# A change to a kernel

A Trainium2 kernel in raw Bass. Each change is traced through the code before it is run; then its result is given, and at the end why.

## The inputs

From the reference program:

~~~python
D_MODEL = 1024
BATCH = 1
SEQ = 1024
DEPTH = 1
DEC_BATCH = 8
DEC_SEQ = 4
PAST_LEN = 8192
PAGE_SIZE = 128
DN_HEADS = 4
DN_DK = 128
DN_DV = 128
DN_CONV = 4
DN_CHUNK = 64
GLA_HEADS = 4
GLA_DK = 64
GLA_DV = 128
GLA_GATE_RANK = 16
GLA_TAU = 16.0
GLA_CHUNK = 64
CONF_DIM = 512
CONF_WIDTH = 31
N_EXPERTS = 64
TOP_K = 8
N_GROUPS = 8
TOPK_GROUPS = 4
EXPERT_FF = 256
SHARED_FF = 256
ROUTE_SCALE = 2.5
MOE_BLOCK = 128
N_BRANCH = 3
BRANCH_DIM = 512
EPS = 1e-6
DN_QK = DN_HEADS * DN_DK
DN_V = DN_HEADS * DN_DV
DN_CONV_CH = 2 * DN_QK + DN_V
GLA_QK = GLA_HEADS * GLA_DK
GLA_V = GLA_HEADS * GLA_DV
IN_SIZES = (DN_CONV_CH, DN_V, DN_HEADS, DN_HEADS, GLA_QK, GLA_QK, GLA_V, GLA_V, GLA_GATE_RANK, 2 * CONF_DIM, N_BRANCH * D_MODEL)
IN_TOTAL = DN_CONV_CH + DN_V + 2 * DN_HEADS + 2 * GLA_QK + 2 * GLA_V + GLA_GATE_RANK + 2 * CONF_DIM + N_BRANCH * D_MODEL
kernel_name = "hybrid_deltanet_gla_conformer_moe_step"
F32 = jnp.float32
~~~

The reference program's inputs, by name, type and shape:

~~~text
x_prompt: float32 [1, 1024, 1024]
x_sample: float32 [8, 4, 1024]
state_delta: float32 [1, 8, 4, 128, 128]
state_delta_conv: float32 [1, 8, 3, 1536]
state_gla: float32 [1, 8, 4, 64, 128]
state_conv: float32 [1, 8, 30, 512]
c_prompt: float32 [1, 1024]
c_sample: float32 [8, 1024]
ada_w: float32 [1, 1024, 6144]
ada_b: float32 [1, 6144]
norm_mix_w: float32 [1, 1024]
w_in: float32 [1, 1024, 7704]
dn_conv_w: float32 [1, 4, 1536]
dn_A_log: float32 [1, 4]
dn_dt_bias: float32 [1, 4]
dn_norm_w: float32 [1, 128]
gla_gate_w: float32 [1, 16, 256]
gla_gate_b: float32 [1, 256]
gla_norm_w: float32 [1, 128]
conf_dw_w: float32 [1, 31, 512]
conf_dw_b: float32 [1, 512]
conf_ln_w: float32 [1, 512]
conf_ln_b: float32 [1, 512]
w_branch: float32 [1, 3, 512, 1024]
w_out: float32 [1, 1024, 1024]
norm_ffn_w: float32 [1, 1024]
router_w: float32 [1, 1024, 64]
router_bias: float32 [1, 64]
exp_w_gate: float32 [1, 64, 1024, 256]
exp_w_up: float32 [1, 64, 1024, 256]
exp_w_down: float32 [1, 64, 256, 1024]
sh_w_gate: float32 [1, 1024, 256]
sh_w_up: float32 [1, 1024, 256]
sh_w_down: float32 [1, 256, 1024]
final_norm_w: float32 [1024]
~~~

## The kernel

This version passes the check below. Parts that the changes do not touch are left out, as marked.

~~~python
from contextlib import ExitStack
import concourse.bass as bass
from concourse import mybir
F32 = mybir.dt.float32
ACT = mybir.ActivationFunctionType
ALU = mybir.AluOpType
AX = mybir.AxisListType
P = 128
D = 1024
KT = D // P
SEQ = 1024
SB, SL = 8, 4
NS = SB * SL
T = SEQ + NS
NCH = 3
CW = T // NCH
C = 128
NC = SEQ // C
H = 4
LEVELS = 7
DNK, DNC = 3, 12
GDK = 64
CFK, CFC = 30, 4
# ... lines 24 to 36 left out
class Area:
    def __init__(self, ap):
        self.ap, self.at, self.size = ap, 0, ap.shape[1]
    def take(self, *shape):
        n = 1
        for s in shape:
            n *= s
        piece = self.ap[:, self.at:self.at + n]
        self.at += n
        assert self.at <= self.size, (self.at, self.size)
        if len(shape) == 1:
            return piece
        names = "abcd"[:len(shape)]
        return piece.rearrange(f"p ({' '.join(names)}) -> p {' '.join(names)}", **dict(zip(names, shape)))
class Steps:
    def __init__(self, eng, sem):
        self.eng, self.sem, self.n, self.base = eng, sem, 0, 0
# ... lines 54 to 56 left out
    def end(self, count):
# ... lines 58 to 74 left out
def bcast(ap, *shape):
    return ap.to_broadcast([ap.shape[0], *shape])
# ... lines 77 to 87 left out
        self.work = self.big[:, 12 * T:12 * T + WORK]
# ... lines 89 to 94 left out
        self.inseq = sb("inseq", SB)
        self.carry = sb("carry", T)
        self.pick = sb("pick", 3 * H, P)
# ... lines 98 to 101 left out
        self.ps = ctx.enter_context(nc.psum_tensor("ps", [P, 8, 512], F32))
    def sem(self, name):
        self.sems.append(self.nc.alloc_semaphore(name))
        return self.sems[-1]
# ... lines 106 to 113 left out
    nc, a, ps = k.nc, k.a, k.ps
# ... lines 115 to 302 left out
        ins = pe.matmul(k.ps[32 * j:32 * j + 32, bank, :], k.cT[:, x, :], slot[:, j * 512:(j + 1) * 512],
                        start=(x == 0), stop=(x == KT - 1))
# ... lines 305 to 307 left out
        ins = pe.transpose(k.ps[:, bank, u * P:(u + 1) * P], k.mod_rows[:, u * P:(u + 1) * P], k.ident[:, :])
# ... lines 309 to 311 left out
    ins = v.tensor_tensor(m.rearrange("p (j u) s -> p j u s", u=4),
                          k.ps[:, bank, :].rearrange("p (u j s) -> p j u s", u=4, j=4)[:, :, :, 0:NSEQ],
                          bcast(k.prm[:, 16 * g:16 * g + 16].rearrange("p (j u) -> p j u", u=4).unsqueeze(3), 4, 4, NSEQ), ALU.add)
# ... lines 315 to 320 left out
def delta_project(k):
    nc, a, ps = k.nc, k.a, k.ps
# ... lines 323 to 337 left out
    before = spare.take(DNC, SB, DNK)
# ... lines 339 to 353 left out
    filled = [k.sem(f"qkv_filled{u}") for u in range(2)]
    emptied = [k.sem(f"qkv_emptied{u}") for u in range(2)]
    conv_done = [k.sem(f"qkv_conv_done{u}") for u in range(2)]
    silu_done, dstep, astep = k.sem("qkv_silu_done"), k.sem("qkv_dve_step"), k.sem("qkv_act_step")
    st_loaded, st_turned, st_copied = k.sem("dn_state_loaded"), k.sem("dn_state_turned"), k.sem("dn_state_copied")
    tails_turned, tails_copied = k.sem("dn_tails_turned"), k.sem("dn_tails_copied")
    stored, x_kept = k.sem("dn_conv_state_stored"), k.sem("dn_x_kept")
# ... lines 361 to 367 left out
        for at, c0, n in ((0, COL["ba"], 2 * H), (2 * H, COL["glr"], 16)):
# ... lines 369 to 376 left out
    with nc.Block() as block:
# ... lines 378 to 536 left out
        def _(v):
# ... lines 538 to 555 left out
            def conv(i):
                for u in range(2):
                    v.wait_ge(emptied[u], i + 2)
                    v.wait_ge(silu_done, i * 2 + (u + 1))
                    for tap in range(DNK + 1):
                        at = i * 2 + tap * DNC + u
# ... lines 562 to 623 left out
def delta_rule(k):
    nc, a, ps = k.nc, k.a, k.ps
    w = Area(k.work[:, k.work_after_qkv:])
    k.gla = k.xT
# ... lines 628 to 635 left out
    x, qe, eGr, S = hi.take(H, C), hi.take(H, C), hi.take(H, C), hi.take(H, C)
# ... lines 637 to 650 left out
    vexp = k.qkv[:, H, 0:SEQ]
# ... lines 652 to 658 left out
    s0_loaded, s_stored = k.sem("dr_s0_loaded"), k.sem("dr_state_stored")
    xs_filled, xs_done, os_filled, vexp_ready, ss_filled, ss_done = (
        k.sem("dr_sample_" + n) for n in ("x_filled", "x_done", "o_filled", "vexp_ready", "s_filled", "s_done"))
    NLV = LEVELS - 1
    SS_BANK = (3, 4, 5, 0)
    def tokens(i):
        return (C, LEVELS, slice(i * C, (i + 1) * C)) if i < NC else (NS, LS, slice(SEQ, T))
# ... lines 666 to 671 left out
    def fill_points():
        at = {}
# ... lines 674 to 693 left out
    with nc.Block() as block:
        @block.sync
        def _(sp):
# ... lines 697 to 705 left out
            for h in range(H):
                sp.dma_start(k.qkv[:, h, 0:SEQ].rearrange("p (b e) -> p b e", b=SB),
                             a["state_delta"][0, :, h].rearrange("b d e -> d b e")).then_inc(s0_loaded, 16)
# ... lines 709 to 714 left out
            for h in range(H):
                sp.wait_ge(ss_done, H + h + 1)
                sp.dma_start(a["sample_state_delta"][0, :, h].rearrange("b d e -> d b e"),
                             k.qkv[:, h, 0:SEQ].rearrange("p (b e) -> p b e", b=SB)).then_inc(s_stored, 16)
            sp.wait_ge(s_stored, 16 * 2 * H)
        @block.tensor
        def _(pe):
            fed = [0]
            def fill(to):
                while fed[0] < to:
                    u, j = divmod(fed[0], KT)
                    f, c = divmod(u, NCH)
                    if j == 0:
                        if c == 0:
                            pe.wait_ge(fill_loaded[f % 3], 16 * (f // 3 + 1))
                        if u >= 2:
                            pe.wait_ge(fill_drained, u - 1)
                    ins = pe.matmul(ps[:, F0 + u % 2, 0:CW], ring[:, f % 3, j, :], k.hT[:, j, c * CW:(c + 1) * CW],
                                    start=(j == 0), stop=(j == KT - 1))
                    if j == KT - 1:
                        ins.then_inc(fill_filled, 1)
                    fed[0] += 1
            for i in range(NC + 1):
                n, levels, cols = tokens(i)
# ... lines 739 to 763 left out
                pe.wait_ge(level_ready, LEVELS * i + 1)
# ... lines 765 to 770 left out
                for l in range(1, levels):
                    pe.wait_ge(level_ready, LEVELS * i + l + 1)
# ... lines 773 to 825 left out
            pe.wait_ge(s0_loaded, 16 * H)
            S0 = [k.qkv[:, h, 0:SEQ].rearrange("p (b e) -> p b e", b=SB) for h in range(H)]
# ... lines 828 to 848 left out
            pe.wait_ge(vexp_ready, 1)
# ... lines 850 to 860 left out
        def _(act):
            drained = [0]
            def drain(by):
                while (drained[0] + 1) * KT <= by:
                    u = drained[0]
                    f, c = divmod(u, NCH)
                    cs = slice(c * CW, (c + 1) * CW)
                    act.wait_ge(fill_filled, u + 1)
                    dst = k.gla[:, f, cs] if f < 8 else k.oT[:, 4 + f - 8, cs]
                    act.activation(dst, ps[:, F0 + u % 2, 0:CW], ACT.Copy, scale=GDK ** -0.5 if f < 2 else 1.0).then_inc(fill_drained, 1)
                    drained[0] += 1
            for i in range(NC + 1):
                n, levels, cols = tokens(i)
# ... lines 874 to 886 left out
                drain(filled_by[i, "products"])
                key_value(1)
                drain(filled_by[i, "turned1"])
                key_value(0)
                drain(filled_by[i, "first"])
                for l in range(1, levels):
                    for p in range(2):
                        act.wait_ge(left_filled, level_at(i, l, p))
                        act.activation(P1[0:n, 2 * p:2 * p + 2, 0:n], ps[0:n, 4 + p, 0:2 * n].rearrange("p (h n) -> p h n", h=2),
                                       ACT.Copy).then_inc(left_done, 1)
                    if l < levels - 1:
                        drain(filled_by[i, "levelxy", l])
                        for p in range(2):
                            act.wait_ge(inv_filled, inverse_at(i, l, p))
                            act.activation(XY[0:n, 2 * p:2 * p + 2, 0, 0:n], ps[0:n, 4 + p, 0:2 * n].rearrange("p (h n) -> p h n", h=2),
                                           ACT.Copy).then_inc(inv_done, 1)
                drain(filled_by[i, "levelx", levels - 1])
                for p in range(2):
# ... lines 905 to 911 left out
                    act.activation(nwT[:, 2 * p:2 * p + 2, 0:n], ps[:, 4 + p, 0:2 * n].rearrange("p (h n) -> p h n", h=2),
                                   ACT.Copy, scale=-1.0).then_inc(w_done, 1)
                if i == NC:
                    break
                drain(filled_by[i, "new"])
                for p in range(2):
                    act.wait_ge(o_filled, 2 * i + p + 1)
                    act.activation(k.qkv[:, 2 * H + 2 * p:2 * H + 2 * p + 2, cols],
                                   ps[:, 4 + p, 0:2 * C].rearrange("p (h n) -> p h n", h=2), ACT.Copy).then_inc(o_done, 1)
                drain(filled_by[i, "end"])
                if i == 0:
                    for h in range(H):
                        q = slice(h * NS, (h + 1) * NS)
                        act.activation(kdecq[q], k.kdec[0:NS, NC, h:h + 1], ACT.Copy).then_inc(columns_ready, 1)
                        act.activation(inq[q], k.inseq[0:NS, :], ACT.Copy).then_inc(columns_ready, 1)
            act.wait_ge(kq_filled, 1)
            act.wait_ge(columns_ready, 2 * H)
            act.activation(kdq, ps[:, 4, 256:256 + P], ACT.Copy, scale=kdecq).then_inc(kdq_done, 1)
# ... lines 930 to 933 left out
            drain(filled_by[NC, "new"])
            drain(filled_by[NC, "end"])
# ... lines 936 to 952 left out
        def _(v):
# ... lines 954 to 957 left out
            for i in range(NC + 1):
                n, levels, cols = tokens(i)
# ... lines 960 to 971 left out
                v.wait_ge(level_ready, LEVELS * i + 1)
                v.tensor_tensor(XY[0:n, :, 1, 0:n], bcast(eye.unsqueeze(1), H, n), lv[0][0:n, :, 0:n], ALU.subtract).then_inc(y0_done, 1)
# ... lines 974 to 977 left out
                if i < NC:
                    v.wait_ge(eg_done, i + 1)
                    v.tensor_tensor(qe[:, :, 0:n], k.qkv[:, 0:H, cols], eGr[:, :, 0:n], ALU.mult).then_inc(qe_done, 1)
# ... lines 981 to 988 left out
                for p in range(2):
                    v.wait_ge(x_filled, 2 * i + p + 1)
                    v.tensor_copy(x[:, 2 * p:2 * p + 2, :], head_bank(p, 0, C, C)).then_inc(x_done, 1)
# ... lines 992 to 1000 left out
            v.tensor_tensor(qex[:, :, :].rearrange("p h (b r) -> p h b r", b=SB)[:, :, :, 0:SL],
                            k.qkv[:, 0:H, SEQ:T].rearrange("p h (b l) -> p h b l", l=SL),
# ... lines 1003 to 1005 left out
            v.tensor_tensor(vexp.rearrange("p (b e) -> p b e", b=SB), bcast(ps[:, 0, 0:P].unsqueeze(1), SB, P),
                            bcast(inq.unsqueeze(2), SB, P), ALU.mult).then_inc(vexp_ready, 1)
            v.wait_ge(os_filled, 1)
            v.tensor_copy(osr, ps[:, 1, 0:P]).then_inc(os_copied, 1)
            for m in range(2 * H):
                half, h = divmod(m, H)
                v.wait_ge(ss_filled, m + 1)
                for b in range(4):
                    bb = 4 * half + b
                    S0 = k.qkv[:, h, bb * P:(bb + 1) * P]
                    ins = v.scalar_tensor_tensor(S0, S0, eGr[:, h, bb * SL + SL - 1:bb * SL + SL],
                                                 ps[:, SS_BANK[h], b * P:(b + 1) * P], ALU.mult, ALU.add)
                ins.then_inc(ss_done, 1)
# ... lines 1019 to 1025 stand in the diff
    nc, a, ps = k.nc, k.a, k.ps
    bcum = k.oT[:, 8:10, :]
    lg, ab = k.oT[:, 10, :], k.oT[:, 11, :]
    t = Area(k.oT[:, 10:12, :].rearrange("p a b -> p (a b)"))
    w = Area(k.work[:, 0:8 * T])
    pick_w, carry_w = Area(k.pick[:, :, :].rearrange("p a b -> p (a b)")), Area(k.carry[:, :])
    ring, gw = k.fill_ring, k.gla_gw
    late = Area(k.work[:, k.work_after_ring:])
    sig = late.take(2, CW)
    sq = Area(k.work[:, 0:8 * T]).take(H, T)
    E = [[w.take(LEVELS + 2, C) for _ in range(2)], [w.take(LEVELS + 2, C), pick_w.take(LEVELS + 2, C)]]
# ... lines 1037 to 1061 stand in the diff
    three = range(NCH)
    units = [("gates", 0, c) for c in three] + [("q", x, 0) for x in three] + [("z", 0, c) for c in three]
    units += [("sum", 0, c) for c in three] + [("gates", 1, c) for c in three] + [("z", 1, c) for c in three]
    units += [("spread", h, c) for h in range(H) for c in three]
    first_units = len(units)
    units += [("z", m, c) for m in (2, 3) for c in three]
    for j in range(CFC):
        for c in three:
            units += [("sig", j, c), ("glu", j, c)]
    SIZE = dict(gates=1, q=4, z=KT, sum=H, spread=1, sig=KT, glu=KT)
    steps = [(u, x) for u, (kind, y, _) in enumerate(units) for x in range(1 if (kind, y) == ("q", 2) else SIZE[kind])]
    ends = [max(n for n, (v, _) in enumerate(steps) if v == u) + 1 for u in range(len(units))]
    on_act = [kind in ("gates", "z", "sig") for kind, _, _ in units]
# ... lines 1075 to 1079 left out
    tile_of = {("z", m): m for m in range(H)}
    for j in range(CFC):
        tile_of["sig", j], tile_of["glu", j] = H + 2 * j, H + 2 * j + 1
    order = {x: u for u, x in enumerate(units)}
    def drains(kind, y=0, c=NCH - 1):
        return nth[order[kind, y, c]]
    last_unit = {tile_of[kind, y]: u for u, (kind, y, _) in enumerate(units) if (kind, y) in tile_of}
    points = {}
    at = first_steps
    for i in range(NC + 1):
# ... lines 1090 to 1098 stand in the diff
        @block.sync
        def _(sp):
# ... lines 1101 to 1119 stand in the diff
            done = [0]
            def fill(to):
                while done[0] < to:
                    u, x = steps[done[0]]
                    kind, y, c = units[u]
                    cs = slice(c * CW, (c + 1) * CW)
                    bank = F0 + u % 2
                    if x == 0:
                        if u >= 2:
                            pe.wait_ge(by_act if on_act[u - 2] else by_dve, nth[u - 2])
                        if kind in ("z", "sig", "glu") and c == 0:
                            f = tile_of[kind, y]
                            pe.wait_ge(k.fill_loaded[f % 3], k.fill_loads[f % 3] + 16 * (f // 3 + 1))
                        if kind == "spread":
                            pe.wait_ge(inverted, 1)
                    if kind == "gates":
                        pe.wait_ge(k.gw_loaded, 16)
                        ins = pe.matmul(ps[:, bank, 0:CW], gw[:, y, :], k.low[:, cs], start=True, stop=True)
                    elif kind == "q":
                        tt = 4 * y + x
                        n = P if tt < NC else NS
                        ins = pe.transpose(ps[0:H, bank, x * P:x * P + n], k.sum_q[0:n, tt, :], k.ident[0:n, 0:n])
                    elif kind == "sum":
                        pe.wait_ge(squared, x + 1)
                        ins = pe.matmul(ps[0:8, bank, 0:CW], k.unit8[:, x, :], sq[:, x, cs], start=(x == 0), stop=(x == H - 1))
                    elif kind == "spread":
                        ins = pe.matmul(ps[:, bank, 0:CW], k.pick8[:, y, :], fac[:, cs], start=True, stop=True)
                    else:
                        ins = pe.matmul(ps[:, bank, 0:CW], ring[:, tile_of[kind, y] % 3, x, :], k.hT[:, x, cs],
                                        start=(x == 0), stop=(x == KT - 1))
                    done[0] += 1
                    if done[0] == ends[u]:
                        ins.then_inc(filled, 1)
            fill(first_steps)
            for i in range(NC + 1):
                n, levels, _, cols = tokens(i)
                u = i % 2
                for p in range(2):
                    pe.wait_ge(kq_ready, 2 * i + p + 1)
                    pe.wait_ge(L_drained, 4 * i + 2 * p + 2)
                    for l in range(levels + 1):
                        for hh in range(2):
                            r = slice(64 * hh, 64 * hh + 64)
                            out = level_bank(hh, n)[:, l * n:(l + 1) * n]
                            if l < levels:
                                pe.matmul(out, Kf[p][r, l, 0:n], E[u][p][r, l, 0:n], start=True, stop=True)
                            else:
                                pe.matmul(out, k.gla[r, 2 + p, cols], k.gla[r, p, cols], start=True, stop=True).then_inc(L_filled, 1)
# ... lines 1168 to 1173 stand in the diff
                    for hh in range(2):
                        ins = pe.transpose(ps[0:n, B4, (1 + hh) * P:(2 + hh) * P], k.gla[:, 4 + 2 * p + hh, cols], k.ident[:, :])
# ... lines 1176 to 1183 stand in the diff
                    pe.wait_ge(at_ready, 4 * i + h + 1)
                    pe.matmul(ps[:, B4, h * C:(h + 1) * C], S[p][:, hh, :], E[u][p][:, LEVELS, :], start=True, stop=False)
                    ins = pe.matmul(ps[:, B4, h * C:(h + 1) * C], kdv[p][:, 1 + hh, :], AT[h][:, :], start=False, stop=True)
                ins.then_inc(O_filled, 1)
                for p in range(2):
                    ins = pe.matmul(ps[:, B5, p * 256:(p + 1) * 256], kdv[p][:, 0, :],
# ... lines 1190 to 1214 stand in the diff
            def drain(to):
                while done[0] < len(units) and ends[done[0]] <= to:
                    u = done[0]
                    kind, y, c = units[u]
                    cs = slice(c * CW, (c + 1) * CW)
                    done[0] += 1
                    if not on_act[u]:
                        continue
                    act.wait_ge(filled, u + 1)
                    src_ps = ps[:, F0 + u % 2, 0:CW]
                    if kind == "gates":
                        if y and c == 0:
                            act.wait_ge(bcum_done, 1)
                        act.activation(lg[:, cs], src_ps, ACT.Identity, bias=k.column("gla_gate_b", y)).then_inc(by_act, 1)
                        if c == NCH - 1:
                            act.wait_ge(lg_abs, y + 1)
                            act.activation(ab[:, :], ab[:, :], ACT.Exp, scale=-1.0).then_inc(astep, 1)
                            act.wait_ge(astep, y + 1)
                            act.activation(ab[:, :], ab[:, :], ACT.Ln, bias=1.0).then_inc(lg_ln, 1)
                    elif kind == "z":
                        act.activation(z[:, y, cs], src_ps, ACT.Silu).then_inc(by_act, 1)
                    else:
                        x = y * NCH + c
                        if x >= 2:
                            act.wait_ge(by_dve, drains("glu", (x - 2) // NCH, (x - 2) % NCH))
                        act.activation(sig[:, x % 2, :], src_ps, ACT.Sigmoid).then_inc(by_act, 1)
            def decays(i, p):
                n, u = tokens(i)[0], i % 2
                act.wait_ge(diff_ready, 2 * i + p + 1)
                act.activation(E[u][p][:, :, 0:n], E[u][p][:, :, 0:n], ACT.Abs).then_inc(astep, 1)
                act.wait_ge(astep, 2 * i + p + 3)
                act.activation(E[u][p][:, :, 0:n], E[u][p][:, :, 0:n], ACT.Exp, scale=-1.0).then_inc(exp_ready, 1)
            drain(ends[5])
            for h in range(H):
                act.activation(sq[:, h, :], src[:, h, :], ACT.Square).then_inc(squared, 1)
            drain(ends[order["gates", 1, NCH - 1]])
            act.wait_ge(by_dve, drains("sum"))
            act.activation(fac[0:8, :], fac[0:8, :], ACT.Sqrt).then_inc(rooted, 1)
            decays(0, 0)
            drain(first_steps)
# ... lines 1255 to 1285 stand in the diff
                n, levels, length, cols = tokens(i)
                b, e = bcum[:, p, cols], E[i % 2][p]
                g.wait_ge(bcum_done, p + 1)
                if i >= 2:
                    g.wait_ge(S_drained, i)
                elif i == 0:
                    g.wait_ge(by_dve, drains("sum"))
                for l in range(levels):
                    s = 1 << l
                    bb = b.rearrange("p (m r) -> p m r", r=2 * s)
                    g.tensor_tensor(e[:, l, 0:n].rearrange("p (m r) -> p m r", r=2 * s), bb,
                                    bcast(bb[:, :, s - 1:s], n // (2 * s), 2 * s), ALU.subtract)
                if n < C:
                    g.memset(e[:, levels:LEVELS, 0:n], 0.0)
                bb = b.rearrange("p (m r) -> p m r", r=length)
                g.tensor_copy(e[:, LEVELS + 1, 0:n], b)
                g.tensor_tensor(e[:, LEVELS, 0:n].rearrange("p (m r) -> p m r", r=length),
                                bcast(bb[:, :, length - 1:length], n // length, length), bb, ALU.subtract).then_inc(diff_ready, 1)
            def queries(i, p):
                n, _, _, cols = tokens(i)
                e = E[i % 2][p][:, 0:LEVELS, 0:n]
                g.wait_ge(kf_ready, 2 * i + p + 1)
                g.tensor_tensor(e, bcast(k.gla[:, p, cols].unsqueeze(1), LEVELS, n), e, ALU.mult).then_inc(kq_ready, 1)
            for i in range(NC + 1):
                for p in range(2):
# ... lines 1311 to 1319 stand in the diff
            done = [0]
            def drain(to):
                while done[0] < len(units) and ends[done[0]] <= to:
                    u = done[0]
                    kind, y, c = units[u]
                    cs = slice(c * CW, (c + 1) * CW)
                    done[0] += 1
                    if on_act[u]:
                        continue
                    bank = F0 + u % 2
                    v.wait_ge(filled, u + 1)
                    if kind == "q":
                        n = 4 * P if y < 2 else NS
                        v.tensor_scalar(fac[0:H, 4 * y * P:4 * y * P + n], ps[0:H, bank, 0:n], float(P) * EPS, None, ALU.mult)\
                         .then_inc(by_dve, 1)
                    elif kind == "sum":
                        if c == 0:
                            v.wait_ge(by_dve, drains("q", 2, 0))
                        v.scalar_tensor_tensor(fac[0:8, cs], ps[0:8, bank, 0:CW], 1.0 / P, fac[0:8, cs], ALU.mult, ALU.add)\
                         .then_inc(by_dve, 1)
                    elif kind == "spread":
                        v.scalar_tensor_tensor(src[:, y, cs], src[:, y, cs], weight, ps[:, bank, 0:CW], ALU.mult, ALU.mult).then_inc(by_dve, 1)
                    else:
                        if (y, c) == (0, 0):
                            v.wait_ge(by_dve, drains("spread", H - 1))
                            v.wait_ge(by_act, drains("z", 3))
                            for h in range(H):
# ... lines 1347 to 1353 stand in the diff
            def log_decay(u):
                v.wait_ge(by_act, drains("gates", u))
                v.scalar_tensor_tensor(ab[:, :], lg[:, :], -1.0, lg[:, :], ALU.mult, ALU.max).then_inc(lg_abs, 1)
                v.wait_ge(lg_ln, u + 1)
                st(v.scalar_tensor_tensor(ab[:, :], lg[:, :], 0.0, ab[:, :], ALU.min, ALU.subtract))
                st(v.tensor_scalar(ab[:, :], ab[:, :], 1.0 / 16.0, None, ALU.mult))
                v.tensor_tensor_scan(bcum[:, u, :], k.carry[:, :], ab[:, :], 0.0, ALU.mult, ALU.add).then_inc(bcum_done, 1)
            def keys(i, p):
                n, _, _, cols = tokens(i)
                e = E[i % 2][p]
                v.wait_ge(exp_ready, 2 * i + p + 1)
                if i:
                    v.wait_ge(T_filled, 2 * i - 1 + p)
                st(v.tensor_tensor(Kf[p][:, :, 0:n], bcast(k.gla[:, 2 + p, cols].unsqueeze(1), LEVELS + 1, n), e[:, 0:LEVELS + 1, 0:n], ALU.mult))
                v.tensor_tensor(e[:, LEVELS, 0:n], k.gla[:, p, cols], e[:, LEVELS + 1, 0:n], ALU.mult).then_inc(kf_ready, 1)
            def masked(i, h):
                n, levels, _, _ = tokens(i)
                return prod[h % 2].rearrange("p a b -> p (a b)")[:, 0:(levels + 1) * n].rearrange("p (l n) -> p l n", n=n)
            def mask(i, h):
                n, levels, _, _ = tokens(i)
                v.wait_ge(L_filled, 4 * i + h + 1)
                if 4 * i + h >= 2:
                    v.wait_ge(at_ready, 4 * i + h - 1)
                out, pr = level_bank(h, n), masked(i, h)
                o3 = out[:, 0:(levels + 1) * n].rearrange("p (l n) -> p l n", n=n)
                if levels == LEVELS:
                    v.tensor_tensor(pr[0:n], o3, k.pair[0:n, :, 0:n], ALU.mult).then_inc(L_drained, 1)
                else:
                    v.tensor_tensor(pr[0:n, 0:levels], o3[:, 0:levels], k.pair[0:n, 0:levels, 0:n], ALU.mult)
                    v.tensor_tensor(pr[0:n, levels], o3[:, levels], k.pair[0:n, LEVELS, 0:n], ALU.mult).then_inc(L_drained, 1)
            def gather(i, h):
                n = tokens(i)[0]
                v.wait_ge(L_drained, 4 * i + h + 3)
                v.tensor_reduce(AT[h][0:n, 0:n], masked(i, h)[0:n].rearrange("p l n -> p n l"), AX.X, ALU.add).then_inc(at_ready, 1)
            st(v.memset(fac[:, :], 1.0))
            drain(ends[5])
            v.sem_inc(L_drained, 2)
            log_decay(0)
            drain(ends[order["sum", 0, NCH - 1]])
# ... lines 1393 to 1398 stand in the diff
            drain(first_steps)
            for p in range(2):
                keys(0, p)
            for i in range(NC + 1):
                u = i % 2
                for p in range(2):
                    if p:
                        drain(points[i, "t0"])
# ... lines 1407 to 1419 stand in the diff
                        ins = v.scalar_tensor_tensor(S[p][r, hh, :], S[p][r, hh, :], E[u][p][r, LEVELS + 1, C - 1:C],
                                                     ps[r, B5, p * 256 + hh * P:p * 256 + (hh + 1) * P], ALU.mult, ALU.add)
# ... lines 1422 to 1446 stand in the diff
    return w.take(2, KT, P), w.take(2, 4, P), w
def conformer_and_merge(k):
    nc, a, ps = k.nc, k.a, k.ps
    w = Area(k.work[:, 0:8 * T])
    k.merged = w.take(KT, T)
    glu = glu_tiles(k)
    ring_g, ring_v, w = merge_rings(k)
    cs, before, taps = w.take(SB, CFK + SL), w.take(CFC, SB * CFK), w.take(CFK + 1, CFC)
    sig = [k.carry[:, 0:T], k.pick[:, :, :].rearrange("p a b -> p (a b)")[:, 0:T]]
    y = k.oT[:, 8:12, :]
    HR = SB // 2 * CFK
    staging = Area(k.oT[:, 8:12, :].rearrange("p a b -> p (a b)"))
    prev_in, taps_in = staging.take(2, CFC * P), staging.take(P)
    NTAP = (CFK + 1) * CFC
    src, gr = k.gla[:, 4:8, :], k.oT[:, 4:8, :]
# ... lines 1462 to 1478 left out
    filled, by_act, by_dve, dstep, stored = (k.sem("cm_" + x) for x in ("side_filled", "side_by_act", "side_by_dve", "dve_step", "stored"))
# ... lines 1480 to 1490 left out
    def drains(kind, x=0, c=NCH - 1):
        return nth[order[kind, x, c]]
    def bank_of(unit):
        return F0 + order[unit] % 2
    def load_item(sp, q):
# ... lines 1496 to 1500 left out
        else:
            sp.sem_inc(w_loaded[s], 16)
        sp.dma_start(ring_v[:, s], wb[n][:, :, m * P:(m + 1) * P]).then_inc(w_loaded[s], 16)
    with nc.Block() as block:
        @block.sync
        def _(sp):
# ... lines 1507 to 1512 left out
            sp.dma_start(a["sample_state_conv"][0, :, 0:CFK - SL, :], a["state_conv"][0, :, SL:CFK, :]).then_inc(stored, 16)
            for q in range(2, NI):
# ... lines 1515 to 1519 left out
                if q == 16:
                    sp.wait_ge(by_act, drains("tail", 1, 0))
                    sp.dma_start(a["prompt_state_conv"][0, 0], last[0:CFK, 0, :]).then_inc(tails_stored, 16)
                    for b in range(SB):
                        sp.dma_start(a["sample_state_conv"][0, b, CFK - SL:CFK, :], last[b * SL:(b + 1) * SL, 1, :]).then_inc(tails_stored, 16)
# ... lines 1525 to 1529 left out
            sp.wait_ge(stored, 16)
            sp.wait_ge(x_loaded, 16)
        @block.tensor
        def _(pe):
            def side(q):
                for unit in SIDE.get(q, ()):
# ... lines 1536 to 1539 left out
                    if u >= 2:
                        pe.wait_ge(by_act if on_act[u - 2] else by_dve, nth[u - 2])
# ... lines 1542 to 1556 left out
                    ins.then_inc(filled, 1)
# ... lines 1558 to 1592 left out
        def _(act):
            def sigmoid(q):
# ... lines 1595 to 1597 left out
                act.activation(chunks(sig[q % 2]), ps[:, 0:3, 0:CW], ACT.Sigmoid).then_inc(sig_done, 1)
            for h in range(H):
                act.activation(sq[:, h, :], src[:, h, :], ACT.Square).then_inc(squared, 1)
            for q in range(NI):
# ... lines 1602 to 1606 left out
                if q == 1:
                    act.wait_ge(by_dve, drains("sum"))
                    act.activation(fac[0:8, :], fac[0:8, :], ACT.Sqrt).then_inc(rooted, 1)
                if q == 12:
                    for x, n in enumerate((CFK, NS)):
                        act.wait_ge(filled, order["tail", x, 0] + 1)
                        act.activation(last[0:n, x, :], ps[0:n, bank_of(("tail", x, 0)), :], ACT.Copy).then_inc(by_act, 1)
# ... lines 1614 to 1617 left out
                if q == 14:
                    act.wait_ge(by_dve, drains("dev"))
# ... lines 1620 to 1626 left out
        def _(v):
            st = Steps(v, dstep)
            tap_at = [0]
            def merge(q):
# ... lines 1631 to 1634 left out
                if n == 0:
                    v.tensor_tensor(chunks(out), ps[:, 3:6, 0:CW], chunks(sg), ALU.mult).then_inc(v_drained, 1)
                    v.wait_ge(v_drained, q + 1)
                    v.sem_inc(item_done, 1)
# ... lines 1639 to 1666 left out
            def side(q):
                for unit in SIDE.get(q, ()):
# ... lines 1669 to 1673 left out
                    v.wait_ge(filled, order[unit] + 1)
# ... lines 1675 to 1682 left out
                    ins.then_inc(by_dve, 1)
# ... lines 1684 to 1689 left out
            for q in range(NI):
# ... lines 1691 to 1697 left out
                if q == 3:
                    v.wait_ge(by_dve, drains("spread", H - 1))
# ... lines 1700 to 1703 left out
                if q == 12:
                    v.wait_ge(by_dve, drains("mean"))
# ... lines 1706 to 1735 left out
def project_out(k):
    nc, a, ps = k.nc, k.a, k.ps
# ... lines 1738 to 1742 left out
    filled, drained, added = k.sem("po_filled"), k.sem("po_drained"), k.sem("po_samples_added")
    router_loaded, shared_loaded, eps_ready = k.sem("po_router_loaded"), k.sem("po_shared_loaded"), k.sem("po_eps_ready")
    squared, gathered, summed, rooted, turned, inverted, spread, normed, sampled, modulated, logits, dstep, stopped = (
        k.sem("po_" + x) for x in ("squared", "squares_added", "summed", "rooted", "turned", "inverted", "spread", "normed", "sampled",
# ... lines 1747 to 1750 left out
    with nc.Block() as block:
        @block.sync
        def _(sp):
            sp.dma_start(rw[:, :, :], a["router_w"][0].rearrange("(k p) e -> p k e", p=P)).then_inc(router_loaded, 16)
            sp.dma_start(k.brow[0:1, :], a["router_bias"]).then_inc(router_loaded, 16)
            for b in range(2, 4):
                sp.wait_ge(filled, 2 * (b - 1))
# ... lines 1758 to 1774 left out
        def _(pe):
            for m in range(KT):
# ... lines 1777 to 1784 left out
                ins.then_inc(filled, 1)
# ... lines 1786 to 1803 left out
            ins.then_inc(spread, 1)
# ... lines 1805 to 1883 left out
def route(k):
    nc, a, ps = k.nc, k.a, k.ps
# ... lines 1886 to 1890 left out
    grp, before = w.take(NT, NG), w.take(NG, NG)
# ... lines 1892 to 1904 left out
    sg, su, spread = tw.take(T), tw.take(T), tw.take(4, P)
# ... lines 1906 to 2168 left out
    nc, a, ps = k.nc, k.a, k.ps
# ... lines 2170 to 2413 left out
        self.spread = [late.take(KT, P), late.take(KT, NS), late.take(KT, P)]
        self.total, self.eps, self.warm = late.take(NT), late.take(1), late.take(1)
        self.loaded, self.stored = [k.sem(f"fi_loaded{t}") for t in range(NT)], [k.sem(f"fi_stored{u}") for u in range(3)]
# ... lines 2417 to 2445 left out
    ps = k.ps
# ... lines 2447 to 2465 left out
    ps = k.ps
# ... lines 2467 to 2482 left out
    ps = k.ps
    st = Steps(v, f.dstep)
# ... lines 2485 to 2546 left out
~~~

## The check

Each version is built for the chip and then run in the instruction-level simulator with its race detector on. The run must end, and the outputs must be finite and agree with the reference within bounds. A version can fail by a data race, a semaphore race, a deadlock, NaN or inf, wrong values, a read of memory that it has not written, or a refusal by the build. The simulator fills memory that was never written with NaN and refuses most reads of bytes that still belong to an earlier tile. The race detector takes semaphore waits and drains, with what follows from them, as order. Queue order serves between TensorE's matmuls and transposes, except in the row-tile case below; on another engine it does not order a compute instruction's write after an earlier compute instruction's read, whatever the distance. It also counts as data races, when nothing orders them, two engines on one PSUM bank and 32-partition quadrant, reads included; two matmuls from different row tiles of one tiling mode into one bank and quadrant; and two Pool instructions in which different Q7 cores both read or both write the same 16 partitions, the cores being counted from each operand's start partition. A wait on an engine's compute instruction covers its earlier compute instructions. Most reads of SBUF or PSUM bytes last written under another tensor's name are refused, padding included.

## Change 1, to the kernel above

~~~diff
--- before.py
+++ after.py
@@ -1019,7 +1019,8 @@
                 if m == H - 1:
                     v.wait_ge(ot_filled, 1)
                     v.tensor_copy(k.qkv[:, 2 * H:3 * H, SEQ:T], ps[:, 2, 0:P].rearrange("p (h n) -> p h n", h=H))
-GLA_FILL = (6, 6, 1, 6, 6, 1, 1)
+GLA_FILL = (6, 5, 1, 6, 5, 1, 1)
+GLA_SAMPLES = 3
 def glu_tiles(k):
     return k.work[:, 8 * T:8 * T + CFC * (CFK + T)].rearrange("p (j t) -> p j t", j=CFC)
 def gla_rule(k):
@@ -1037,25 +1038,25 @@
     Kf = [w.take(LEVELS + 1, C) for _ in range(2)]
     kdv = [(w, pick_w)[p].take(3, P) for p in range(2)]
     AT = [w.take(C) for _ in range(H)]
+    kexp = [Area(k.work[:, 8 * T - 2 * SB * P:8 * T]).take(2, SB, P)[:, p] for p in range(2)]
     fac = w.take(T)
     S = [carry_w.take(2, P) for _ in range(2)]
-    head_q, head_f = carry_w.take(H, NS), carry_w.take(H, NS)
+    pair_q = carry_w.take(2, SB, 2, SL)
     prod = [t.take(LEVELS + 1, C) for _ in range(2)]
     src, z = k.qkv[:, 2 * H:3 * H, :], k.oT[:, 0:H, :]
     glu = glu_tiles(k)
     win = a["w_in"][0].rearrange("(k p) n -> p k n", p=P)
     weight = k.column("dn_norm_w")
-    S0 = [k.gla[0:GDK, h, 0:SEQ].rearrange("p (b e) -> p b e", b=SB) for h in range(H)]
-    vexp = [x.rearrange("p a b -> p (a b)")[:, 0:SB * P] for x in (Kf[0], Kf[1], E[1][0], E[1][1])]
+    S0 = [Area(glu[:, 2:4, :].rearrange("p j t -> p (j t)")).take(2, SB, P)[:, p] for p in range(2)]
     B4, B5, F0 = 4, 5, 6
     L_filled, L_drained, T_filled, T_drained, O_filled, O_drained, S_filled, S_drained = (
         k.sem("gr_" + x) for x in ("levels_filled", "levels_drained", "turned_filled", "turned_drained",
                                    "out_filled", "out_drained", "state_filled", "state_drained"))
-    diff_ready, exp_ready, kf_ready, kq_ready, at_ready, vexp_ready, astep, stored, shifted = (
-        k.sem("gr_" + x) for x in ("diff_ready", "exp_ready", "kf_ready", "kq_ready", "at_ready", "vexp_ready", "act_step", "state_stored",
-                                   "head_rows_shifted"))
-    kdv_zeroed, gate_ahead = k.sem("gr_kdv_zeroed"), k.sem("gr_gate_loaded_ahead")
-    s0_loaded = [k.sem(f"gr_s0_loaded{h}") for h in range(H)]
+    diff_ready, exp_ready, kf_ready, kq_ready, at_ready, kexp_ready, astep, stored, pair_q_ready = (
+        k.sem("gr_" + x) for x in ("diff_ready", "exp_ready", "kf_ready", "kq_ready", "at_ready", "kexp_ready", "act_step", "state_stored",
+                                   "pair_q_ready"))
+    kexp_zeroed, gate_ahead = k.sem("gr_kexp_zeroed"), k.sem("gr_gate_loaded_ahead")
+    s0_loaded, s0_filled, s0_renewed, s0_stored = (k.sem("gr_s0_" + x) for x in ("loaded", "filled", "renewed", "stored"))
     lg_abs, lg_ln, bcum_done, squared, rooted, inverted, oa_done, dstep = (
         k.sem("gr_" + x) for x in ("lg_abs", "lg_ln", "bcum_done", "squared", "rooted", "inverted", "oa_done", "dve_step"))
     filled, by_act, by_dve = k.sem("gr_fill_filled"), k.sem("gr_fill_by_act"), k.sem("gr_fill_by_dve")
@@ -1090,9 +1091,15 @@
         for name, n in zip(("h0", "h1", "t0", "h2", "h3", "t1", "end"), GLA_FILL):
             at = min(at + n, len(steps))
             points[i, name] = at
+        if i == GLA_SAMPLES:
+            for m in range(SB):
+                at = min(at + 2, len(steps))
+                points[i, m] = at
+            points[i, "end"] = at
     points[NC, "end"] = len(steps)
     def tokens(i):
-        return (C, LEVELS, C, slice(i * C, (i + 1) * C)) if i < NC else (NS, 2, SL, slice(SEQ, T))
+        c = i - (i > GLA_SAMPLES)
+        return (NS, 2, SL, slice(SEQ, T)) if i == GLA_SAMPLES else (C, LEVELS, C, slice(c * C, (c + 1) * C))
     def level_bank(h, n):
         return ps[0:n, 2 * (h % 2):2 * (h % 2) + 2, :].rearrange("p a b -> p (a b)")
     with nc.Block() as block:
@@ -1101,19 +1108,24 @@
             for f in range(3, len(tiles)):
                 sp.wait_ge(filled, last_unit[f - 3] + 1)
                 sp.dma_start(ring[:, f % 3], win[:, :, tiles[f]:tiles[f] + P]).then_inc(k.fill_loaded[f % 3], 16)
+                if f == tile_of["sig", 1]:
+                    sp.wait_ge(by_dve, drains("glu", 0, 0))
+                    for h in range(H):
+                        r = slice(64 * (h % 2), 64 * (h % 2) + 64)
+                        sp.dma_start(S0[h // 2][r], a["state_gla"][0, :, h].rearrange("b d e -> d b e")).then_inc(s0_loaded, 16)
+                if f == tile_of["sig", 2]:
+                    sp.wait_ge(s0_renewed, SB)
+                    for h in range(H):
+                        r = slice(64 * (h % 2), 64 * (h % 2) + 64)
+                        sp.dma_start(a["sample_state_gla"][0, :, h].rearrange("b d e -> d b e"), S0[h // 2][r]).then_inc(s0_stored, 16)
             sp.wait_ge(filled, order["gates", 1, NCH - 1] + 1)
             sp.dma_start(merge_rings(k)[0][:, 0], win[:, :, COL["br"]:COL["br"] + P]).then_inc(gate_ahead, 16)
-            sp.wait_ge(L_filled, 4 * NC)
-            for h in range(H):
-                sp.dma_start(S0[h], a["state_gla"][0, :, h].rearrange("b d e -> d b e")).then_inc(s0_loaded[h], 16)
-            sp.wait_ge(S_drained, NC + 1)
+            sp.wait_ge(S_drained, NC + 2)
             for h in range(H):
                 r = slice(64 * (h % 2), 64 * (h % 2) + 64)
                 sp.dma_start(a["prompt_state_gla"][0, 0, h], S[h // 2][r, h % 2, :]).then_inc(stored, 16)
-            for h in range(H):
-                sp.wait_ge(S_drained, NC + 1 + 2 * (h + 1))
-                sp.dma_start(a["sample_state_gla"][0, :, h].rearrange("b d e -> d b e"), S0[h]).then_inc(stored, 16)
-            sp.wait_ge(stored, 16 * 2 * H)
+            sp.wait_ge(s0_stored, 16 * H)
+            sp.wait_ge(stored, 16 * H)
             sp.wait_ge(gate_ahead, 16)
         @block.tensor
         def _(pe):
@@ -1168,6 +1180,8 @@
                     fill(points[i, f"h{2 * p + 1}"])
                     if p == 0:
                         pe.wait_ge(O_drained, i + 1)
+                        if i == GLA_SAMPLES + 1:
+                            pe.wait_ge(s0_renewed, SB)
                     else:
                         pe.wait_ge(T_drained, 2 * i + 1)
                     pe.transpose(ps[0:n, B4, 0:P], Kf[p][:, LEVELS, 0:n], k.ident[:, :])
@@ -1176,8 +1190,33 @@
                     ins.then_inc(T_filled, 1)
                     fill(points[i, f"t{p}"])
                 pe.wait_ge(T_drained, 2 * i + 2)
-                if i == NC:
-                    break
+                if i == GLA_SAMPLES:
+                    outs = ps[:, B4, 0:H * NS].rearrange("p (h b l) -> p h b l", h=H, b=SB)
+                    pe.wait_ge(pair_q_ready, 1)
+                    pe.wait_ge(s0_loaded, 16 * H)
+                    for p in range(2):
+                        for b in range(SB):
+                            pe.matmul(outs[:, 2 * p:2 * p + 2, b, :], S0[p][:, b, :], pair_q[:, p, b], start=(p == 0 and b == 0), stop=False)
+                    for h in range(H):
+                        p, hh = divmod(h, 2)
+                        pe.wait_ge(at_ready, 4 * i + h + 1)
+                        ins = pe.matmul(ps[:, B4, h * NS:(h + 1) * NS], kdv[p][0:NS, 1 + hh, :], AT[h][0:NS, 0:NS],
+                                        start=False, stop=(h == H - 1))
+                    ins.then_inc(O_filled, 1)
+                    pe.wait_ge(S_drained, i + 1)
+                    for m in range(SB):
+                        p, half = divmod(m, 4)
+                        pe.wait_ge(kexp_ready, p + 1)
+                        if m == 1:
+                            pe.wait_ge(O_drained, i + 2)
+                        if m >= 2:
+                            pe.wait_ge(s0_renewed, m - 1)
+                        for b in range(2):
+                            ins = pe.matmul(ps[:, (B5, B4)[m % 2], b * 256:(b + 1) * 256], kexp[p][:, 2 * half + b, :],
+                                            kdv[p][:, 1:3, :].rearrange("p a b -> p (a b)"), start=True, stop=True)
+                        ins.then_inc(s0_filled, 1)
+                        fill(points[i, m])
+                    continue
                 pe.wait_ge(S_drained, i + 1)
                 for h in range(H):
                     p, hh = divmod(h, 2)
@@ -1190,25 +1229,6 @@
                                     kdv[p][:, 1:3, :].rearrange("p a b -> p (a b)"), start=True, stop=True)
                 ins.then_inc(S_filled, 1)
                 fill(points[i, "end"])
-            pe.wait_ge(shifted, 1)
-            for h in range(H):
-                p, hh = divmod(h, 2)
-                pe.wait_ge(s0_loaded[h], 16)
-                pe.wait_ge(at_ready, 4 * NC + h + 1)
-                out = ps[:, B4, h * NS:(h + 1) * NS]
-                pe.matmul(out, kdv[p][0:NS, 1 + hh, :], AT[h][0:NS, 0:NS], start=True, stop=False)
-                for b in range(SB):
-                    ins = pe.matmul(out[:, b * SL:(b + 1) * SL], S0[h][:, b, :], head_q[0:GDK, h, b * SL:(b + 1) * SL],
-                                    start=False, stop=(b == SB - 1))
-            ins.then_inc(O_filled, 1)
-            fill(points[NC, "end"])
-            for m in range(2 * H):
-                h, half = divmod(m, 2)
-                p, hh = divmod(h, 2)
-                pe.wait_ge(S_drained, NC + m if m else NC + 1)
-                pe.wait_ge(vexp_ready, h + 1)
-                pe.matmul(ps[0:GDK, B5 if m % 2 else 0, :], kdv[p][:, 0, GDK * hh:GDK * hh + GDK],
-                          vexp[h][:, half * 512:(half + 1) * 512], start=True, stop=True).then_inc(S_filled, 1)
         @block.scalar
         def _(act):
             done = [0]
@@ -1255,31 +1275,24 @@
             act.sem_inc(O_drained, 1)
             decays(0, 1)
             for i in range(NC + 1):
-                n, _, _, cols = tokens(i)
+                n, u, cols = tokens(i)[0], i % 2, tokens(i)[3]
+                if i == GLA_SAMPLES:
+                    act.wait_ge(kf_ready, 2 * i + 2)
+                    for p in range(2):
+                        for hh in range(2):
+                            r = slice(64 * hh, 64 * hh + 64)
+                            ins = act.activation(pair_q[r, p, :, hh, :], E[u][p][r, LEVELS, 0:NS].rearrange("p (b l) -> p b l", l=SL), ACT.Copy)
+                    ins.then_inc(pair_q_ready, 1)
                 for p in range(2):
                     drain(points[i, "h3" if p else "h1"])
                     act.wait_ge(T_filled, 2 * i + p + 1)
-                    if i == NC:
-                        act.wait_ge(kdv_zeroed, p + 1)
                     act.activation(kdv[p][0:n, :, :].rearrange("p a b -> p (a b)"), ps[0:n, B4, 0:3 * P], ACT.Copy).then_inc(T_drained, 1)
                     if i < NC:
                         decays(i + 1, p)
-                if i == NC:
-                    break
                 drain(points[i, "t1"])
                 act.wait_ge(O_filled, i + 1)
-                act.activation(k.gla[:, 4:8, cols], ps[:, B4, :].rearrange("p (h n) -> p h n", h=H), ACT.Copy).then_inc(O_drained, 1)
+                act.activation(k.gla[:, 4:8, cols], ps[:, B4, 0:H * n].rearrange("p (h n) -> p h n", h=H), ACT.Copy).then_inc(O_drained, 1)
                 drain(points[i, "end"])
-            drain(points[NC, "t1"])
-            for p in range(2):
-                act.wait_ge(kq_ready, 2 * NC + p + 1)
-                for hh in range(2):
-                    act.activation(head_q[0:GDK, 2 * p + hh, :], E[0][p][64 * hh:64 * hh + 64, LEVELS, 0:NS], ACT.Copy)
-                    ins = act.activation(head_f[0:GDK, 2 * p + hh, :], E[0][p][64 * hh:64 * hh + 64, LEVELS + 1, 0:NS], ACT.Copy)
-            ins.then_inc(shifted, 1)
-            act.wait_ge(O_filled, NC + 1)
-            act.activation(k.gla[:, 4:8, SEQ:T], ps[:, B4, 0:H * NS].rearrange("p (h n) -> p h n", h=H), ACT.Copy).then_inc(O_drained, 1)
-            drain(points[NC, "end"])
         @block.gpsimd
         def _(g):
             def differences(i, p):
@@ -1311,9 +1324,11 @@
                     differences(i, p)
                 for p in range(2):
                     queries(i, p)
-            g.wait_ge(S_filled, NC)
-            for p in range(2):
-                g.memset(kdv[p][:, 0, :], 0.0).then_inc(kdv_zeroed, 1)
+                if i == 0:
+                    g.wait_ge(by_dve, drains("spread", H - 1))
+                    for p in range(2):
+                        ins = g.memset(kexp[p], 0.0)
+                    ins.then_inc(kexp_zeroed, 1)
         @block.vector
         def _(v):
             st = Steps(v, dstep)
@@ -1347,7 +1362,10 @@
                                 ins = v.tensor_tensor(z[:, h, :], z[:, h, :], src[:, h, :], ALU.mult)
                             ins.then_inc(oa_done, 1)
                             v.wait_ge(oa_done, 1)
-                            st(v.memset(glu[:, :, 0:CFK], 0.0))
+                            st(v.memset(glu[:, 0:2, 0:CFK], 0.0))
+                        if (y, c) == (2, 0):
+                            v.wait_ge(s0_stored, 16 * H)
+                            st(v.memset(glu[:, 2:4, 0:CFK], 0.0))
                         v.wait_ge(by_act, nth[u - 1])
                         v.tensor_tensor(glu[:, y, CFK + c * CW:CFK + (c + 1) * CW], ps[:, bank, 0:CW], sig[:, (y * NCH + c) % 2, :], ALU.mult)\
                          .then_inc(by_dve, 1)
@@ -1393,6 +1411,7 @@
             log_decay(1)
             v.wait_ge(bcum_done, 2)
             v.memset(S[0][:, :, :], 0.0)
+            v.memset(pair_q[:, :, :, :, :], 0.0)
             v.memset(S[1][:, :, :], 0.0).then_inc(S_drained, 1)
             v.wait_ge(rooted, 1)
             v.reciprocal(fac[0:8, :], fac[0:8, :]).then_inc(inverted, 1)
@@ -1407,13 +1426,32 @@
                     for step in (mask, gather):
                         for hh in range(2):
                             step(i, 2 * p + hh)
+                    drain(points[i, ("h1", "h3")[p]])
                     if i < NC:
-                        drain(points[i, ("h1", "h3")[p]])
                         keys(i + 1, p)
-                if i == NC:
-                    break
                 drain(points[i, "t1"])
-                v.wait_ge(S_filled, i + 1)
+                if i == GLA_SAMPLES:
+                    v.wait_ge(kexp_zeroed, 1)
+                    for p in range(2):
+                        v.wait_ge(T_drained, 2 * i + p + 1)
+                        v.tensor_tensor(kexp[p][0:NS], bcast(kdv[p][0:NS, 0, :].unsqueeze(1), SB, P),
+                                        bcast(k.inseq[0:NS, :].unsqueeze(2), SB, P), ALU.mult).then_inc(kexp_ready, 1)
+                    for m in range(SB):
+                        p, half = divmod(m, 4)
+                        v.wait_ge(s0_filled, m + 1)
+                        for b in range(2):
+                            bb = 2 * half + b
+                            for hh in range(2):
+                                r = slice(64 * hh, 64 * hh + 64)
+                                ins = v.scalar_tensor_tensor(S0[p][r, bb, :], S0[p][r, bb, :],
+                                                             E[u][p][r, LEVELS + 1, bb * SL + SL - 1:bb * SL + SL],
+                                                             ps[r, (B5, B4)[m % 2], b * 256 + hh * P:b * 256 + (hh + 1) * P], ALU.mult, ALU.add)
+                        ins.then_inc(s0_renewed, 1)
+                        drain(points[i, m])
+                    v.wait_ge(s0_renewed, SB)
+                    v.sem_inc(S_drained, 1)
+                    continue
+                v.wait_ge(S_filled, i + 1 - (i > GLA_SAMPLES))
                 for p in range(2):
                     for hh in range(2):
                         r = slice(64 * hh, 64 * hh + 64)
@@ -1422,25 +1460,6 @@
                 ins.then_inc(S_drained, 1)
                 v.wait_ge(S_drained, i + 2)
                 drain(points[i, "end"])
-            drain(points[NC, "t1"])
-            for h in range(H):
-                p, hh = divmod(h, 2)
-                if h == 0:
-                    v.wait_ge(shifted, 1)
-                v.wait_ge(T_drained, 2 * NC + p + 1)
-                v.tensor_tensor(vexp[h][0:NS, :].rearrange("p (b e) -> p b e", b=SB),
-                                bcast(kdv[p][0:NS, 1 + hh, :].unsqueeze(1), SB, P),
-                                bcast(k.inseq[0:NS, :].unsqueeze(2), SB, P), ALU.mult).then_inc(vexp_ready, 1)
-            drain(points[NC, "end"])
-            for m in range(2 * H):
-                h, half = divmod(m, 2)
-                v.wait_ge(S_filled, NC + m + 1)
-                for b in range(4):
-                    bb = 4 * half + b
-                    ins = v.scalar_tensor_tensor(S0[h][:, bb, :], S0[h][:, bb, :],
-                                                 head_f[0:GDK, h, bb * SL + SL - 1:bb * SL + SL],
-                                                 ps[0:GDK, B5 if m % 2 else 0, b * P:(b + 1) * P], ALU.mult, ALU.add)
-                ins.then_inc(S_drained, 1)
 TAPS = (10, 11, 8, 9, 9, 11, 11, 11, 11, 11, 11, 11)
 def merge_rings(k):
     w = Area(k.work[:, 8 * T + CFC * (CFK + T):])
~~~

### Trace

1. The diff, in order.
- `GLA_FILL` drops from 27 to 25 steps; `GLA_SAMPLES = 3`.
- Buffers: `kexp` (work columns 8T-2048 to 8T), `pair_q` (in carry), `S0` now in `glu[:, 2:4]`; `head_q`, `head_f`, `vexp` go. Seven semaphores leave and seven arrive.
- Points `(3, 0..7)`; `tokens` puts the samples at i=3.
- SP: S0 load after tile 6, store after tile 8; final waits.
- PE: sample branch with banks B4/B5; the tail goes.
- ACT: `pair_q` copies, shared drain, tail removed.
- Pool: `kexp` memset replaces the `kdv` memset.
- DVE: split `glu` memset, `pair_q` memset, `kexp` product, state renewal, `S_filled` offset.

2. Space. T=1056, 8T=8448. `w` holds three E tiles (3456), Kf (to 5504), kdv[0] (to 5888), AT (to 6400). `kexp` is 6400..8448; `fac` is 6400..7456. They overlap. Carry: S 512 + `pair_q` 128 = 640, under 1056. `S0` needs 2048 of 2172 columns.

3. Does the Pool memset hit live `fac`? Pool waits `by_dve` for `drains("spread", H - 1)`. That DVE drain waits for the last spread matmul, the last reader of `fac`; sqrt and reciprocal come before it. The ring (3072 columns) cannot fit below 8448 beside `w`. DVE waits `kexp_zeroed` before writing rows 0:32. Closed.

4. Fill points. First steps: 3+9+24+12+3+24+12 = 87. z2 and z3 end at 135; pairs j end at 183, 231, 279, 327. Iterations: i=0 ends 112, i=1 137, i=2 162. i=3: 168, 173, 174, 180, 185, 186, 187, then m gives 189..203. i=4 228, i=5 253, i=6 278, i=7 303, i=8 327 by the min. All 327 steps are covered.

5. Can SP hang PE? `S0` load waits for glu(0,0), which ends at 151; DVE drains it at h3 of i=2 (160). PE first waits `s0_loaded` in i=3. SP then loads tile 7 once sig(0,2) ends at 175, and tile 8 once glu(0,2) ends at 183, then waits `s0_renewed` 8. PE in i=3 goes to step 203, using tiles 6 and 7 only (tile 7 first at step 191, m=2). Tile 8 starts at 231, tile 9 at 239. No cycle.

6. Fill waits in the m loop. Unit sig(1,1) starts at step 199 (m=6) and needs sig(1,0), end 191, drained by ACT. ACT reaches `drain(points[i, "end"])` (203) after its O copy, which PE released before m=0. glu(1,0) at 191 needs glu(0,2), end 183, drained by DVE at h3 (185). Elsewhere, past z(2,0), a unit's predecessor by two ends 8 steps before its start, and ACT and DVE drain to h1, where PE's first fill of an iteration also stops, 11 steps past the last end. Closed.

7. Does `pair_q` hold zeros off the diagonal, in order? DVE memsets after `bcum_done` 2, when the scans reading carry are done. ACT waits `kf_ready` 8, a later DVE instruction, so the memset is covered. Those keys(3,*) are issued in DVE's iteration 2 and need only ACT's decays(3,*), already past. Block rows 64hh go with column group hh, so K=128 contracts each head against its own rows.

8. PSUM bits in B4. Transposes leave bits set there. Only p=0,b=0 has `start=True`; the Trainium skill (PSUM page) states that this clears the whole bank on the quadrants written, here all four. The other 15 S0 matmuls find clear bits on their own columns and overwrite; the four AT matmuls add. K=128 and K=32 are different tiling modes. T_drained 8 precedes the first write. Sound.

9. B4/B5 rotation. m=0 on B5 waits `S_drained` 4, iteration 2 done. m=1 on B4 waits `O_drained` 5: one initial plus iterations 0..3. m=2 waits renewed 1, m=7 waits 6, each the previous user of the bank. At i=4 the B4 transpose waits `s0_renewed` 8, and B5 waits `S_drained` 5. No engine meets another in a bank.

10. State values. `kexp` rows 32..127 are zero; `kdv` rows 32..127 hold i=2's finite data, contributing zero. Output rows 64hh and columns b*256+hh*128 pick the matching head. Index 2*half+b runs 0..7 for each p. Scalar is column 4bb+3 of E[1][p] slot LEVELS+1, which queries leave alone.

11. Is E[1] or kdv overwritten too soon? differences(5) waits `S_drained` 5, incremented only after `s0_renewed` 8, which follows PE's `pair_q_ready` wait. ACT's kdv write at i=4 needs T_filled 9, after PE's wait on renewed 8; the DVE `kexp` reads precede that.

12. Counts. `S_drained`: 1 + 9 = 10 = NC+2. DVE waits `S_filled` 3 at i=2, 4 at i=4, 8 at i=8; PE increments it on the eight prompt chunks. The added `sem_inc` follows a wait on all its predecessors. `s0_loaded`, `s0_stored` are awaited at the full 64.

13. The removed tail. The order of shared semaphores stays: O_filled and O_drained once per iteration, T pairs per iteration. The ACT write to `k.gla[:, 4:8, cols]` has width H*n, 128 for samples, and follows the transposes by O_filled.

14. Does `S0` clash with `glu`? The first memset is now only 0:2; glu(1,*) stays in j=1. glu(2,0), ending at 247 in i=5, waits `s0_stored` 64 before the memset of 2:4. Stores are issued after renewed 8, so they finish. Region users before glu(0,0) are partly in omitted lines; the DVE drain follows the gates, q and spread work.

15. Operand legality. Engines start at partitions 0 or 64; each renewal has matching starts. The product has two free dims. The `pair_q` memset has four free dims, within the 4-D layout the SBUF page gives. No PSUM operand reaches Pool.

16. Weighing. No fault was met. The riskiest access is the in-place use of `glu[:, 2:4]` for `S0`, closed by `v.wait_ge(s0_stored, 16 * H)`, with the `kexp`/`fac` overlap next, closed by Pool's spread wait. The forecast is a pass, with residual doubt in omitted placement lines.

Verdict before the run: it passes the check (chance of passing: 86 in 100).

### Result

The version passed the check. It also gave the right result on a Trainium2 chip.

## Why change 1 passed

A near version failed with a data race:

~~~text
RaceCondition: Single-core race (core 0)
WRITE(pick) without proper synchronization with prior op READ(pick) which is DVE instruction #611, but this WRITE is only synchronized with DVE instructions through #609.
Prior Instruction I-6467 : DVE TensorScalarPtr wait:S[gr_s0_filled]>=7 out=[dt.float32@big_set+24828:[[39040, 64], [1, 128]]] in=[dt.float32@big_set+24828:[[39040, 64], [1, 128]], dt.float32@pick_set+1043:[[1536, 64], [1, 1]], dt.float32@ps_set+2560:[[4096, 64], [1, 128]]] op0=AluOpType.mult reverse0=False op1=AluOpType.add reverse1=False apply_transpose=False is_tensor_scalar_addr=False is_scalar_tensor_tensor=True is_tensor_tensor_scan=False negate_second_output=False 
[cut]
~~~

From that version to this one:

~~~diff
--- before.py
+++ after.py
@@ -1449,4 +1449,5 @@
                         ins.then_inc(s0_renewed, 1)
                         drain(points[i, m])
+                    v.wait_ge(s0_renewed, SB)
                     v.sem_inc(S_drained, 1)
                     continue
~~~

The place that could most easily break is the release of `E[1]` after the sample step. At i=3 the DVE renewals take their per-partition scalar from `E[u][p][r, LEVELS + 1, bb * SL + SL - 1:bb * SL + SL]`. Pool rewrites the same tiles in `differences(5, p)`, and its guard is `g.wait_ge(S_drained, i)`, here 5. On prompt chunks that increment rides on the last renewal. On the sample step it is a separate `v.sem_inc(S_drained, 1)`. The Trainium skill's PSUM page states that a sequencer-only instruction waits only for earlier ones to be dispatched, not completed.

`v.wait_ge(s0_renewed, SB)` on DVE, just before the increment, makes value 5 imply that all eight groups finished. The near version lacks only that line. Its message names a DVE read at `wait:S[gr_s0_filled]>=7`, which is m=6, with a scalar at `pick_set+1043`. That is slot 8 times 128 plus 19, so bb=4 in `E[1][1]`. The writer is not named; likely it is Pool in `differences(5, 1)`.

The message says the write is ordered only through #609. That likely is the end of m=5, reached because PE waits `s0_renewed` 6 before m=7. PE's wait for 8 stands at i=4, and DVE's bare increment did not depend on it.

The trace in hindsight. The forecast was right. Step 11 decided it: `S_drained` 5 is "incremented only after `s0_renewed` 8", so `differences(5)` cannot overwrite `E[1]` early. Step 12 repeats that the increment "follows a wait on all its predecessors". Step 16 ranked the reuse of `glu[:, 2:4]` and the `kexp`/`fac` overlap as the riskiest accesses; the near run shows a third that also hung on one line.

Step 5 is false in "using tiles 6 and 7 only": i=3 fills steps 162 to 202, which also use tile 5 (to 166 and 175 to 182) and tile 4 (167 to 174). Both were loaded earlier, so the deadlock argument stands. Step 7 is false in saying that `keys(3,*)` "need only ACT's decays(3,*)": `keys` also waits `T_filled`, at 5 and 6 here. ACT itself waited for those counts in iteration 2, so the conclusion stands.

Step 14 rested partly on omitted lines about earlier users of the region; the pass, in the simulator and on the chip, met no fault there.

To carry over. When a buffer's release moves from an increment attached to the last reader to a separate `sem_inc`, check that the same engine first waits for the completion of every reader, and compute which later overwrite that count admits.
